# Retiming of the start phase, the first two FFN units' weight loads and sums, and the interleaved modulation columns

A Trainium2 kernel in Tile, reviewed for correctness before it was run.

## The reference

~~~python
import math
import jax, jax.numpy as jnp
from jax import lax
import numpy as np
D_MODEL = 1024
BATCH = 1
SEQ = 1024
DEPTH = 2
MIX_W = D_MODEL
SSD_HEAD_DIM = 64
SSD_INNER = MIX_W // 2
SSD_HEADS = SSD_INNER // SSD_HEAD_DIM
SSD_GROUPS = 2
SSD_HPG = SSD_HEADS // SSD_GROUPS
SSD_STATE = 128
SSD_CONV_K = 4
SSD_CHUNK = 256
SSD_CONV_CH = SSD_INNER + 2 * SSD_GROUPS * SSD_STATE
SSD_PROJ_W = SSD_INNER + SSD_CONV_CH + SSD_HEADS
POOL_W = MIX_W // 4
POOL_WINDOWS = (2, 4, 8, 16)
POOL_GROUPS = len(POOL_WINDOWS)
POOL_CH = POOL_W // POOL_GROUPS
ATT_HEAD_DIM = 64
ATT_W = MIX_W - SSD_INNER - POOL_W
ATT_HEADS = ATT_W // ATT_HEAD_DIM
ATT_PATTERNS = ((128, 1), (512, 4), (2048, 16))
ATT_BLOCK = 128
ROT_DIM = ATT_HEAD_DIM // 4
ROPE_THETA = 500000.0
IN_W = SSD_PROJ_W + POOL_W + 3 * ATT_W
FFN_DIM = 2816
FFN_CONV_K = 3
NORM_EPS = 1e-6
kernel_name = "hybrid_ssd_pool_dilated_attn_trunk"
F32 = jnp.float32
def rmsnorm(x, g):
    xf = x.astype(F32)
    y = xf * lax.rsqrt(jnp.mean(xf * xf, axis=-1, keepdims=True) + NORM_EPS)
    return (y * g.astype(F32)).astype(x.dtype)
def causal_dwconv(x, w, b):
    k, ch = w.shape
    y = lax.conv_general_dilated(x, w.astype(x.dtype)[:, None, :], window_strides=(1,),
                                 padding=[(k - 1, 0)], dimension_numbers=("NWC", "WIO", "NWC"),
                                 feature_group_count=ch)
    return y + b.astype(x.dtype)
def ssd_chunked(xs, da, bm, cm):
    b, s, g, j, p = xs.shape
    n = bm.shape[-1]
    pad = (-s) % SSD_CHUNK
    sp = s + pad
    nc = sp // SSD_CHUNK
    q = SSD_CHUNK
    xs = jnp.pad(xs, ((0, 0), (0, pad), (0, 0), (0, 0), (0, 0))).reshape(b, nc, q, g, j, p)
    da = jnp.pad(da, ((0, 0), (0, pad), (0, 0), (0, 0))).reshape(b, nc, q, g, j)
    bm = jnp.pad(bm, ((0, 0), (0, pad), (0, 0), (0, 0))).reshape(b, nc, q, g, n)
    cm = jnp.pad(cm, ((0, 0), (0, pad), (0, 0), (0, 0))).reshape(b, nc, q, g, n)
    a_cum = jnp.cumsum(da, axis=2)
    acs = jnp.moveaxis(a_cum, 2, -1)
    seg = acs[..., :, None] - acs[..., None, :]
    causal = jnp.tril(jnp.ones((q, q), dtype=bool))
    lmat = jnp.exp(jnp.where(causal, seg, -jnp.inf))
    cb = jnp.einsum("bclgn,bcsgn->bcgls", cm, bm)
    y_diag = jnp.einsum("bcgjls,bcsgjp->bclgjp", cb[:, :, :, None] * lmat, xs)
    decay_states = jnp.exp(a_cum[:, :, -1:] - a_cum)
    states = jnp.einsum("bclgn,bclgj,bclgjp->bcgjpn", bm, decay_states, xs)
    chunk_decay = jnp.exp(a_cum[:, :, -1])
    def step(h, inp):
        st, dec = inp
        return h * dec[..., None, None] + st, h
    h0 = jnp.zeros((b, g, j, p, n), xs.dtype)
    _, h_in = lax.scan(step, h0, (jnp.moveaxis(states, 1, 0), jnp.moveaxis(chunk_decay, 1, 0)))
    h_in = jnp.moveaxis(h_in, 0, 1)
    y_off = jnp.einsum("bclgn,bcgjpn,bclgj->bclgjp", cm, h_in, jnp.exp(a_cum))
    return (y_diag + y_off).reshape(b, sp, g, j, p)[:, :s]
def ssd_mixer(p_in, conv_w, conv_b, dt_bias, a_log, d_skip, norm_g):
    b, s, _ = p_in.shape
    z = p_in[..., :SSD_INNER].astype(F32)
    xbc = p_in[..., SSD_INNER:SSD_INNER + SSD_CONV_CH]
    dt = p_in[..., SSD_INNER + SSD_CONV_CH:].astype(F32)
    xbc = jax.nn.silu(causal_dwconv(xbc, conv_w, conv_b)).astype(F32)
    xs = xbc[..., :SSD_INNER].reshape(b, s, SSD_GROUPS, SSD_HPG, SSD_HEAD_DIM)
    bm = xbc[..., SSD_INNER:SSD_INNER + SSD_GROUPS * SSD_STATE].reshape(b, s, SSD_GROUPS, SSD_STATE)
    cm = xbc[..., SSD_INNER + SSD_GROUPS * SSD_STATE:].reshape(b, s, SSD_GROUPS, SSD_STATE)
    dt = jax.nn.softplus(dt + dt_bias.astype(F32)).reshape(b, s, SSD_GROUPS, SSD_HPG)
    a = -jnp.exp(a_log.astype(F32)).reshape(SSD_GROUPS, SSD_HPG)
    y = ssd_chunked(xs * dt[..., None], dt * a, bm, cm)
    y = y + d_skip.astype(F32).reshape(SSD_GROUPS, SSD_HPG, 1) * xs
    y = y.reshape(b, s, SSD_GROUPS, SSD_HPG * SSD_HEAD_DIM) * jax.nn.silu(z).reshape(b, s, SSD_GROUPS, -1)
    y = y * lax.rsqrt(jnp.mean(y * y, axis=-1, keepdims=True) + NORM_EPS)
    y = y * norm_g.astype(F32).reshape(SSD_GROUPS, -1)
    return y.reshape(b, s, SSD_INNER)
def pool_mixer(u, pool_w, pool_scale):
    b, s, _ = u.shape
    u = u.astype(F32).reshape(b, s, POOL_GROUPS, POOL_CH)
    cs = jnp.cumsum(u, axis=1)
    outs = []
    for gi, w in enumerate(POOL_WINDOWS):
        cg = cs[:, :, gi]
        lag = jnp.pad(cg, ((0, 0), (w, 0), (0, 0)))[:, :s]
        cnt = jnp.minimum(jnp.arange(1, s + 1), w).astype(F32)[None, :, None]
        outs.append((cg - lag) / cnt)
    pooled = jnp.stack(outs, axis=2)
    y = jnp.einsum("bsgc,gcd->bsgd", pooled - u, pool_w.astype(F32))
    return y.reshape(b, s, POOL_W) * pool_scale.astype(F32)
def partial_rope(t, cos, sin):
    half = ROT_DIM // 2
    t1, t2 = t[..., :half], t[..., half:ROT_DIM]
    c, s = cos[:, :, None], sin[:, :, None]
    return jnp.concatenate([t1 * c - t2 * s, t2 * c + t1 * s, t[..., ROT_DIM:]], axis=-1)
def dilated_branch(q, k, v, window, dilation):
    b, s, h, e = q.shape
    L = s // dilation
    steps = window // dilation
    n_prev = -(-steps // ATT_BLOCK)
    nb = -(-L // ATT_BLOCK)
    lp = nb * ATT_BLOCK
    def strided(t):
        t = t.reshape(b, L, dilation, h, e).transpose(0, 2, 3, 1, 4)
        t = jnp.pad(t, ((0, 0), (0, 0), (0, 0), (0, lp - L), (0, 0)))
        return t.reshape(b, dilation, h, nb, ATT_BLOCK, e)
    def band(t):
        tp = jnp.pad(t, ((0, 0), (0, 0), (0, 0), (n_prev, 0), (0, 0), (0, 0)))
        return jnp.concatenate([tp[:, :, :, j:j + nb] for j in range(n_prev + 1)], axis=4)
    qb, kb, vb = strided(q), strided(k), strided(v)
    kband, vband = band(kb), band(vb)
    sc = jnp.einsum("bdhnqe,bdhnke->bdhnqk", qb, kband) * (e ** -0.5)
    qi = jnp.arange(ATT_BLOCK)[:, None] + n_prev * ATT_BLOCK
    kj = jnp.arange((n_prev + 1) * ATT_BLOCK)[None, :]
    rel = qi - kj
    kpos = jnp.arange(nb)[:, None, None] * ATT_BLOCK + kj[None] - n_prev * ATT_BLOCK
    valid = (rel >= 0) & (rel <= steps) & (kpos >= 0)
    sc = jnp.where(valid, sc, -jnp.inf)
    m = jnp.max(sc, axis=-1, keepdims=True)
    p = jnp.exp(sc - m)
    l = jnp.sum(p, axis=-1)
    o = jnp.einsum("bdhnqk,bdhnke->bdhnqe", p, vband) / l[..., None]
    lse = m[..., 0] + jnp.log(l)
    o = o.reshape(b, dilation, h, lp, e)[:, :, :, :L].transpose(0, 3, 1, 2, 4).reshape(b, s, h, e)
    lse = lse.reshape(b, dilation, h, lp)[..., :L].transpose(0, 3, 1, 2).reshape(b, s, h)
    return o, lse
def dilated_attention(qkv, cos, sin):
    b, s, _ = qkv.shape
    qkv = qkv.astype(F32)
    q = partial_rope(qkv[..., :ATT_W].reshape(b, s, ATT_HEADS, ATT_HEAD_DIM), cos, sin)
    k = partial_rope(qkv[..., ATT_W:2 * ATT_W].reshape(b, s, ATT_HEADS, ATT_HEAD_DIM), cos, sin)
    v = qkv[..., 2 * ATT_W:].reshape(b, s, ATT_HEADS, ATT_HEAD_DIM)
    outs, lses = [], []
    for window, dilation in ATT_PATTERNS:
        o, lse = dilated_branch(q, k, v, window, dilation)
        outs.append(o)
        lses.append(lse)
    wts = jax.nn.softmax(jnp.stack(lses, axis=0), axis=0)
    o = jnp.einsum("rbsh,rbshe->bshe", wts, jnp.stack(outs, axis=0))
    return o.reshape(b, s, ATT_W)
def conv_ffn(h, up, conv_w, conv_b, down):
    hid = causal_dwconv(h @ up, conv_w, conv_b)
    g, u = jnp.split(hid, 2, axis=-1)
    return (jax.nn.silu(g) * u) @ down
def setup_inputs(seed: int = 0) -> dict:
    key = jax.random.key(seed)
    ks = jax.random.split(key, 24)
    nrm = lambda k, shape, scale: jax.random.normal(k, shape, F32) * scale
    dt = jnp.exp(jax.random.uniform(ks[9], (DEPTH, SSD_HEADS), F32) * (math.log(0.1) - math.log(0.001))
                 + math.log(0.001))
    return {
        "x": nrm(ks[0], (BATCH, SEQ, D_MODEL), 1.0),
        "c": nrm(ks[1], (BATCH, D_MODEL), 1.0),
        "positions": (jax.random.randint(ks[2], (BATCH, 1), 0, 1024, jnp.int32)
                      + jnp.arange(SEQ, dtype=jnp.int32)[None, :]),
        "ada_w": nrm(ks[3], (DEPTH, D_MODEL, 6 * D_MODEL), 0.5 * D_MODEL ** -0.5),
        "ada_b": nrm(ks[4], (DEPTH, 6 * D_MODEL), 0.02),
        "norm1_g": 1.0 + nrm(ks[5], (DEPTH, D_MODEL), 0.02),
        "w_in": nrm(ks[6], (DEPTH, D_MODEL, IN_W), D_MODEL ** -0.5),
        "ssd_conv_w": nrm(ks[7], (DEPTH, SSD_CONV_K, SSD_CONV_CH), SSD_CONV_K ** -0.5),
        "ssd_conv_b": nrm(ks[8], (DEPTH, SSD_CONV_CH), 0.02),
        "ssd_dt_bias": dt + jnp.log(-jnp.expm1(-dt)),
        "ssd_a_log": jnp.log(jax.random.uniform(ks[10], (DEPTH, SSD_HEADS), F32, 1.0, 16.0)),
        "ssd_d": 1.0 + nrm(ks[11], (DEPTH, SSD_HEADS), 0.02),
        "ssd_norm_g": 1.0 + nrm(ks[12], (DEPTH, SSD_INNER), 0.02),
        "pool_w": nrm(ks[13], (DEPTH, POOL_GROUPS, POOL_CH, POOL_CH), POOL_CH ** -0.5),
        "pool_scale": 1.0 + nrm(ks[14], (DEPTH, POOL_W), 0.02),
        "w_out": nrm(ks[15], (DEPTH, MIX_W, D_MODEL), MIX_W ** -0.5),
        "norm2_g": 1.0 + nrm(ks[16], (DEPTH, D_MODEL), 0.02),
        "ffn_up": nrm(ks[17], (DEPTH, D_MODEL, 2 * FFN_DIM), D_MODEL ** -0.5),
        "ffn_conv_w": nrm(ks[18], (DEPTH, FFN_CONV_K, 2 * FFN_DIM), FFN_CONV_K ** -0.5),
        "ffn_conv_b": nrm(ks[19], (DEPTH, 2 * FFN_DIM), 0.02),
        "ffn_down": nrm(ks[20], (DEPTH, FFN_DIM, D_MODEL), FFN_DIM ** -0.5),
        "final_g": 1.0 + nrm(ks[21], (D_MODEL,), 0.02),
    }
def reference(x, c, positions, ada_w, ada_b, norm1_g, w_in, ssd_conv_w, ssd_conv_b, ssd_dt_bias,
              ssd_a_log, ssd_d, ssd_norm_g, pool_w, pool_scale, w_out, norm2_g, ffn_up, ffn_conv_w,
              ffn_conv_b, ffn_down, final_g):
    inv_freq = ROPE_THETA ** (-jnp.arange(0, ROT_DIM, 2, dtype=F32) / ROT_DIM)
    ang = positions.astype(F32)[..., None] * inv_freq
    cos, sin = jnp.cos(ang), jnp.sin(ang)
    c_act = jax.nn.silu(c)
    a0 = SSD_PROJ_W
    a1 = SSD_PROJ_W + POOL_W
    for i in range(DEPTH):
        mod = (c_act @ ada_w[i] + ada_b[i])[:, None, :]
        sh1, sc1, g1, sh2, sc2, g2 = jnp.split(mod, 6, axis=-1)
        h = rmsnorm(x, norm1_g[i]) * (1.0 + sc1) + sh1
        proj = h @ w_in[i]
        y_ssd = ssd_mixer(proj[..., :a0], ssd_conv_w[i], ssd_conv_b[i], ssd_dt_bias[i],
                          ssd_a_log[i], ssd_d[i], ssd_norm_g[i])
        y_pool = pool_mixer(proj[..., a0:a1], pool_w[i], pool_scale[i])
        y_att = dilated_attention(proj[..., a1:], cos, sin)
        mix = jnp.concatenate([y_ssd, y_pool, y_att], axis=-1).astype(x.dtype)
        x = x + g2.dtype.type(1) * g1 * (mix @ w_out[i]) if False else x + g1 * (mix @ w_out[i])
        h = rmsnorm(x, norm2_g[i]) * (1.0 + sc2) + sh2
        x = x + g2 * conv_ffn(h, ffn_up[i], ffn_conv_w[i], ffn_conv_b[i], ffn_down[i])
    return rmsnorm(x, final_g)
_drawn_inputs = setup_inputs
def setup_inputs(seed=0):
    import zlib
    import numpy as np
    out = dict(_drawn_inputs(seed))
    spreads = {}
    factors = {'norm1_g': 5.718,
     'ssd_conv_b': 29.745,
     'ssd_d': 64.0,
     'ssd_norm_g': 48.961,
     'pool_scale': 8.0,
     'norm2_g': 6.903,
     'ffn_conv_b': 7.22,
     'final_g': 7.428}
    for name, (base, spread) in spreads.items():
        noise = np.random.default_rng([zlib.crc32(name.encode()), seed]).standard_normal(out[name].shape)
        drawn = base * np.exp(spread * noise) if base else spread * noise
        out[name] = __import__('jax').numpy.asarray(drawn.astype(out[name].dtype))
    for name, factor in factors.items():
        out[name] = (out[name] * factor).astype(out[name].dtype)
    return out
~~~

## The kernel before

This version passed the check below.

Parts that the change does not touch are left out, as marked.

~~~python
import math
from contextlib import ExitStack
import concourse.bass as bass
import concourse.tile as tile
from concourse import mybir
from concourse._compat import with_exitstack
F32 = mybir.dt.float32
F32R = mybir.dt.float32r
I32 = mybir.dt.int32
AF = mybir.ActivationFunctionType
ALU = mybir.AluOpType
PSUM = bass.MemoryType.PSUM
T = 1024
D = 1024
L = 2
EPS = 1e-6
NFF = 22
GROUPS = (4, 4, 4, 4, 2, 4)
ORDER = ("a1 A1 B0 a1 A1 C0 a3 A1 a2 A2 X0 A2 a3 A1 a1 X1 A1 a2 b1 z0 b2 s1 A1 B1 A1 b1 s1 b2 s1 A1 s1 b2 z1 "
         "s1 A1 b1 s3 b4 C1 A2 s1 A1 X3 A1 X2 A3 u0 m1 t1 A2 m1 t1 A1 t1 u1 A1 z2 p0 p1 o t1 z3 t2 x q1 t2 y "
         "q3 n1 v0 q3 n1 q1 v1")
START = "x0 x1 c0 h0 w0 S0 S1 C0 R0 R1 H0 X0 M0 c1 h1 w1 C1 H1 N1"
WP4 = 8 * 132
RING = ("ex",) * 6 + ("pm", "pt") * 2 + ("xd", "bc", "th") * 2
CUTS = ((0, 512, 1024), (0, 512, 1024), (0, 512, 768, 1024))
_COLS = [("n1g", 8), ("n2g", 8), ("adab", 48), ("cw", 32), ("cb", 8), ("sng", 4), ("psc", 2),
         ("dsk", 4), ("dtb", 8), ("alog", 8)]
_OFF = {}
_n = 0
for _k, _w in _COLS:
    _OFF[_k] = _n
    _n += _w
NPAR = _n
CH_B = (4, 8)
CH_C = (5, 9)
CH_XS = (6, 7, 10, 11)
CH_Z = (12, 13, 14, 15)
CH_U = (16, 17)
@with_exitstack
def tile_trunk(ctx, tc, xT_d, c_d, ck_d, adas_d, pos_d, par_d, pff_d, fg_d, adaw_d, win_d, wv_d, poolw_d, wout_d, up_d, down2_d, down_d,
# ... lines 41 to 45 left out
    const = ctx.enter_context(tc.tile_pool(name="const", bufs=1))
    hp = ctx.enter_context(tc.tile_pool(name="hp", bufs=16))
    iop = ctx.enter_context(tc.tile_pool(name="iop", bufs=16))
    p4p = ctx.enter_context(tc.tile_pool(name="p4p", bufs=3))
    p2p = ctx.enter_context(tc.tile_pool(name="p2p", bufs=3))
    rawp = ctx.enter_context(tc.tile_pool(name="rawp", bufs=2))
    whp = ctx.enter_context(tc.tile_pool(name="whp", bufs=4))
    wlp = ctx.enter_context(tc.tile_pool(name="wlp", bufs=4))
    smp = ctx.enter_context(tc.tile_pool(name="smp", bufs=2))
    psA = ctx.enter_context(tc.tile_pool(name="psA", bufs=2, space=PSUM))
    psB = ctx.enter_context(tc.tile_pool(name="psB", bufs=4, space=PSUM))
    drp = ctx.enter_context(tc.tile_pool(name="drp", bufs=1, space=bass.MemoryType.DRAM))
    nosync = mybir.DependencyInfo(mybir.DependencyClass.NoSync, mybir.DependencyReason.DATA)
    sync = mybir.DependencyInfo(mybir.DependencyClass.Sync, mybir.DependencyReason.DATA)
    def after(ins, dep, info=nosync):
        if dep is not None:
            tc.add_manual_dep(ins.ins, dep.ins.name, info, reason="order of the phases")
        return ins
    def ht(name):
        return hp.tile([128, T], F32R, tag="h", name=name)
    def io(name, dt=F32):
        return iop.tile([128, T], dt, tag="io", name=name)
    def p4(name, dt=F32, n=T):
        return p4p.tile([128, WP4], dt, tag="p4", name=name)[:, 0:n]
    def p2(name, tag, bufs):
        return p2p.tile([128, 512], F32, tag=tag, name=name, bufs=bufs)
    def pa(name):
        return psA.tile([128, T], F32, tag="pa", name=name)
    def pb(name, tag):
        return psB.tile([128, 512], F32, tag=tag, name=name, bufs=2 if tag == "ps" else 1)
    def sm(name, n, tag=None, bufs=None):
        return smp.tile([128, n], F32, tag=tag or name, name=name, bufs=bufs or 1)
    HALF = (slice(0, 512), slice(512, 1024))
    PARTS = [[slice(a, b) for a, b in zip(p, p[1:])] for p in CUTS]
    ident = const.tile([128, 128], F32, name="ident")
    tri = const.tile([128, 128], F32, name="tri")
    ones = const.tile([128, 128], F32, name="ones")
    neg = const.tile([128, 512], F32, name="neg")
    crow = const.tile([128, 40], F32, name="crow")
    fg = const.tile([128, 8], F32, name="fg")
    eps = const.tile([128, 1], F32, name="eps")
    cact = const.tile([128, D], F32, name="cact")
    ccol = const.tile([128, 8], F32, name="ccol")
    par = [const.tile([128, NPAR], F32, name=f"par{l}") for l in range(L)]
    mod = [const.tile([128, 48], F32, name=f"mod{l}") for l in range(L)]
    mod2 = const.tile([128, 8], F32, name="mod2")
    acol = [const.tile([128, 16], F32, name=f"acol{l}") for l in range(L)]
    nc.gpsimd.memset(ones, 1.0)
    nc.gpsimd.memset(eps, EPS)
    nc.scalar.dma_start(ccol, ck_d)
    nc.scalar.dma_start(cact, c_d.to_broadcast([128, D]))
    nc.scalar.dma_start(par[0], par_d[0])
    nc.scalar.dma_start(ident, cmask_d[0, :, 0:128])
    def P(l, key, i=0, n=1):
        o = _OFF[key] + i
        return par[l][:, o:o + n]
    x = []
    act.activation(ccol, ccol, AF.Silu)
    act.activation(cact, cact, AF.Silu)
    def ada_col(l, j, take=None):
        for i in range(2):
            r = take("araw") if take else rawp.tile([128, 528], F32, tag="raw", name="araw")[:, 0:512]
            nc.sync.dma_start(r, adaw_d[l, j, :, HALF[i]])
            dve.scalar_tensor_tensor(r, r, 1.0, cact[:, HALF[i]], ALU.mult, ALU.mult,
                                     accum_out=mod[l][:, j:j + 1] if i == 0 else mod2[:, j % 8:j % 8 + 1])
        if j % 8 == 7:
            s = slice(j - 7, j + 1)
            dve.tensor_tensor(mod[l][:, s], mod[l][:, s], mod2, op=ALU.add)
            ada_fin(l, j // 8, 0, 8)
    def ada_fin(l, part, k, n):
        s = slice(part * 8 + k, part * 8 + k + n)
        dve.tensor_tensor(mod[l][:, s], mod[l][:, s], P(l, "adab", part * 8 + k, n), op=ALU.add)
        if part in (1, 4):
            w = (0 if part == 1 else 8) + k
            dve.scalar_tensor_tensor(acol[l][:, w:w + n], mod[l][:, s], 1.0,
                                     P(l, "n1g" if part == 1 else "n2g", k, n), ALU.add, ALU.mult)
    def wcast(raw, n):
        hi = whp.tile([128, 528], F32R, tag="wh", name="whi")
        lo = wlp.tile([128, 528], F32R, tag="wl", name="wlo")
        act.copy(hi[:, 0:n], raw)
        dve.tensor_tensor(lo[:, 0:n], raw, hi[:, 0:n].bitcast(F32), op=ALU.subtract)
        return hi, lo
    def wload(src, n):
        return [wcast(wraw(src[:, i * n:(i + 1) * n], n), n) for i in range(2)]
    def vweights(l):
        return wload(wv_d[l, 0], 528) + wload(wv_d[l, 1], 528)
    def table(dep):
        return after(nc.scalar.preload_act_table_set("natural_log_exp_and_others"), dep)
    def rstd_from(ss_ps, n, out, tmp, tab):
        after(act.activation(out, ss_ps, AF.Ln, bias=eps, scale=1.0 / n), tab)
        act.activation(out, out, AF.Exp, scale=-0.5)
        dve.scalar_tensor_tensor(tmp, out, -0.5 / n, out, ALU.mult, ALU.mult)
        dve.scalar_tensor_tensor(tmp, ss_ps, n * EPS, tmp, ALU.add, ALU.mult)
        dve.scalar_tensor_tensor(out, tmp, 1.5, out, ALU.add, ALU.mult)
    def square_add(acc, t, first, eng=dve):
        if first:
            return act.activation(acc, t, AF.Square)
        sq = p2("sq", "nh", 3)[:, 0:acc.shape[-1]]
        r = act.activation(sq, t, AF.Square)
        eng.tensor_tensor(acc, acc, sq, op=ALU.add)
        return r
    def rstd(acc, n, tab):
        w = acc.shape[-1]
        ps = pb("ssps", "pt")[:, 0:w]
        mm(ps, ones, acc, start=True, stop=True)
        rs = p2("rs", "nr", 2)[:, 0:w]
        rstd_from(ps, n, rs, acc, tab)
        return rs
    def rstd_begin(acc, n, tag, tab):
        nb = acc.shape[-1] // 128
        ps = pa("ssps")[:, 0:512] if tag == "pa" else pb("ssps", tag)
        for b in range(nb):
            mm(ps[:, b:b + 1], acc[:, b * 128:(b + 1) * 128], ones[:, 0:1], start=True, stop=True)
        r, t = sm("rcol", 4, bufs=2), sm("rtmp", 4, bufs=2)
        rstd_from(ps[:, 0:nb], n, r[:, 0:nb], t[:, 0:nb], tab)
        return ps, r, nb
    def rstd_spread(ps, r, nb):
        for b in range(nb):
            spread_last[0] = mm(ps[:, b * 128:(b + 1) * 128], r[:, b:b + 1].to_broadcast([128, 128]), ident, start=True, stop=True)
        return ps[:, 0:nb * 128]
    spread_last = [None]
    def modulate(l, which, k, hs, rs, hi, lo):
        t = p2("ht", "nh", 3)[:, 0:rs.shape[-1]]
        dve.scalar_tensor_tensor(t, x[k][:, hs], acol[l][:, which * 8 + k:which * 8 + k + 1], rs, ALU.mult, ALU.mult)
        j = (24 if which else 0) + k
        shc = mod[l][:, j:j + 1]
        act.activation(hi[k][:, hs], t, AF.Identity, bias=shc)
        dve.scalar_tensor_tensor(lo[k][:, hs], t, shc, hi[k][:, hs].bitcast(F32), ALU.add, ALU.subtract)
    def htiles(name):
        t = [(ht(f"{name}h"), ht(f"{name}l")) for _ in range(8)]
        return [a for a, _ in t], [b for _, b in t]
    def gemm(ps, w, hi, lo, s, kk):
        n = len(w)
# ... lines 179 to 183 left out
    def cols(hi, lo, n):
        return [(hi[:, k * 128:(k + 1) * 128], lo[:, k * 128:(k + 1) * 128]) for k in range(n)]
    def chunk_w(src):
        return [w for hi, lo in wload(src, 512) for w in cols(hi, lo, 4)]
    def proj_half(w, ps, hi, lo, hf):
        gemm(ps[:, HALF[hf]], w, hi, lo, HALF[hf], range(8))
    def proj(src, hi, lo, name, begun=None):
        if begun:
            w, ps = begun
        else:
            w, ps = chunk_w(src), pa(name)
            proj_half(w, ps, hi, lo, 0)
        proj_half(w, ps, hi, lo, 1)
        return ps
    def wspare(raw, p4s):
# ... lines 199 to 201 left out
        else:
            hi, lo = [p2p.tile([128, 512], F32R, tag="th", name="wkeep", bufs=2)[:] for _ in range(2)]
# ... lines 204 to 206 left out
    def wraw(src, n):
        raw = rawp.tile([128, 528], F32, tag="raw", name="wraw")
        nc.sync.dma_start(raw[:, 0:n], src)
        return raw[:, 0:n]
    hh = htiles("h1")
    acc = p4("xacc")
    rs, wv0, rss = p4("xrs"), [], []
    scr, shr = [None, None], [None, None]
    def start(t):
# ... lines 216 to 218 left out
        if i == "x":
            for k in ks:
                x.append(io(f"x{k}"))
                nc.sync.dma_start(x[k], xT_d[k])
        elif i == "S":
            for k in ks:
                sq = p4("xsq") if k else acc
                xtab = act.activation(sq, x[k], AF.Square)
                if k:
                    dve.tensor_tensor(acc, acc, sq, op=ALU.add)
            if n:
                xtab = table(xtab)
        elif i == "c":
            if n == 1:
                scr[n] = [p2("sraw", t, m) for t, m in (("nh", 3),) * 3 + (("pm", 2),) * 2 + (("pt", 2),) * 2 + (("th", 2),)]
            else:
                scr[n] = [r[:, s] for r in [io("sraw") for _ in ks] for s in HALF]
            for j, r in enumerate(scr[n]):
                nc.sync.dma_start(r, adas_d[n * 4 + j // 2, :, HALF[j % 2]])
        elif i == "h":
            shr[n] = [io("araw") for _ in ks]
            for k in ks:
                nc.sync.dma_start(shr[n][k % 4], adaw_d[0, k])
        elif i == "w":
            wv0.extend(wload(wv_d[0, n], 528))
        elif i == "H":
            for k in ks:
                r = shr[n][k % 4]
                dve.scalar_tensor_tensor(r, r, 1.0, cact, ALU.mult, ALU.mult, accum_out=mod[0][:, k:k + 1])
                ada_fin(0, 0, k, 1)
        elif i == "C":
            row = pb("scrow", "ps")
            for j in range(8):
                mm(row[0:1], ccol[:, j:j + 1], scr[n][j], start=j == 0, stop=j == 7)
            rsb = p2("scr", "th", 2)
            act.copy(rsb[0:1], row[0:1])
            col = pb("sccol", "po")
            for j in range(4):
                mm(col[:, j:j + 1], rsb[0:1, j * 128:(j + 1) * 128], ones[0:1, 0:1], start=True, stop=True)
            act.copy(mod[0][:, 8 + n * 4:12 + n * 4], col[:, 0:4])
            ada_fin(0, 1, n * 4, 4)
        elif i == "R":
            if n == 0:
                rss.extend(rstd_begin(acc[:, HALF[hf]], D, ("pt", "pa")[hf], xtab) for hf in range(2))
            else:
                for hf in range(2):
                    act.copy(rs[:, HALF[hf]], rstd_spread(*rss[hf]))
        elif i == "X":
            for k in ks:
                dve.tensor_tensor(x[k], x[k], rs, op=ALU.mult)
        elif i == "M":
            for k in ks:
                t = p4("xt")
                act.activation(t, x[k], AF.Identity, scale=acol[0][:, k:k + 1], bias=mod[0][:, k:k + 1])
                act.copy(hh[0][k], t)
                last = dve.tensor_tensor(hh[1][k], t, hh[0][k].bitcast(F32), op=ALU.subtract)
        else:
            for k in ks:
                t = p4("xt")
                shc = mod[0][:, k:k + 1]
                dve.scalar_tensor_tensor(t, x[k], acol[0][:, k:k + 1], rs, ALU.mult, ALU.mult)
                act.activation(hh[0][k], t, AF.Identity, bias=shc)
                last = dve.scalar_tensor_tensor(hh[1][k], t, shc, hh[0][k].bitcast(F32), ALU.add, ALU.subtract)
    last = xtab = None
    for t in START.split():
        start(t)
    nc.scalar.dma_start(crow, crow_d)
    posi = smp.tile([128, 64], I32, tag="dtsp", name="posi", bufs=1)
    nc.scalar.dma_start(posi, pos_d)
    trig_d = drp.tile([2, 8, 2, T], F32, name="trig_d")
    rope_d = drp.tile([128, T], F32, name="rope_d")
# ... lines 290 to 293 left out
    x_d = drp.tile([8, 128, T], F32, name="x_d")
    def rope_table(dep):
# ... lines 296 to 298 left out
        rr = sm("angr", 64, tag="rc")
        after(dve.tensor_copy(ang, posi), last)
        dve.tensor_scalar(ang, ang, crow[:, 0:1], None, op0=ALU.mult)
        MAGIC = 1.5 * 2.0 ** 23
# ... lines 303 to 310 left out
        PI_ = 3.1415925
# ... lines 312 to 345 left out
    def layer(l, hi, lo, end, st):
# ... lines 347 to 356 left out
        def rope(j):
            R = p4("R")
# ... lines 359 to 388 left out
        VX = io("VX")
        vx = VX[:].rearrange("p (r n) -> p r n", r=4)
        v_d = drp.tile([T, 256], F32, name=f"v_d{l}")
# ... lines 392 to 396 left out
        def vdiag(j):
            VY = io("VY")
# ... lines 399 to 437 left out
        acs_d = drp.tile([8, 2, 512], F32, name=f"acs_d{l}")
# ... lines 439 to 473 left out
        def attention(j):
            qq, kk, ql = stack(j)
            vy = vdiag(j)
            OF, OT, OL = p4("OF", n=WP4), p4("OT", n=WP4), p4("OL", n=WP4)
# ... lines 478 to 483 left out
            for r in range(4):
                S = pb("S", "ps")
                P = p2("P", "pm", 2)
# ... lines 487 to 497 left out
                PT = p2("PT", "pt", 2)
                act.copy(PT, tp)
                O = pb("O", "po")
# ... lines 501 to 508 left out
            o_d = drp.tile([T, 132], F32, name=f"o_d{l}{j}")
# ... lines 510 to 512 left out
            for i in range(8):
                k0, n = max(i - 1, 0) * 128, min(i + 1, 2) * 128
                qs = slice(i * 128, i * 128 + 128)
                S = pb("S", "ps")
                P = p2("P", "pm", 2)
# ... lines 518 to 527 left out
                PT = p2("PT", "pt", 2)
                act.copy(PT[:, 0:2 * n], tp[:, 0:2 * n])
                O = pb("O", "po")
# ... lines 531 to 539 left out
            M = sm("M", 16).rearrange("p (b h) -> p b h", h=2)
            W = sm("W", 32).rearrange("p (i b h) -> p i b h", i=2, h=2)
            Z = sm("Z", 32).rearrange("p (i b h) -> p i b h", i=2, h=2)
# ... lines 543 to 584 left out
        def ssd_chunk(g, c, Bt, Ct, xs, H):
# ... lines 586 to 592 left out
            cb = smp.tile([128, 256], F32, tag="cb", name="cb", bufs=2)
            dve.tensor_tensor(cb[:, 0:128], pr[:, 0:128], tri, op=ALU.mult)
            act.copy(cb[:, 128:256], pr[:, 128:256])
            xd = smp.tile([128, 2, 4, 64], F32, tag="xd", name="xd", bufs=2)
            p4h = pr[:, 256:512].rearrange("p (h e) -> p h e", h=4)
            dve.tensor_tensor(xd[:, 0], p4h, dt3[:, c, h4].unsqueeze(2).to_broadcast([128, 4, 64]), op=ALU.mult)
            bc = smp.tile([128, 512], F32, tag="bc", name="bc", bufs=2)
            nc.gpsimd.dma_start(bc, acs_d[c, g:g + 1].to_broadcast([128, 512]))
            bc4 = bc[:].rearrange("p (j h n) -> p j h n", j=2, h=2)
            E = p2("E", "nr", 2)
# ... lines 603 to 615 left out
            if c < 7:
# ... lines 617 to 619 left out
                Hn = smp.tile([128, 256], F32, tag="H", name=f"H{g}", bufs=2)
# ... lines 621 to 644 left out
        def ssd_norm(g):
            Y = xs[2 * g:2 * g + 2]
            for j in range(2):
                dve.scalar_tensor_tensor(Y[j], Y[j], 0.5, z[g * 2 + j], ALU.mult, ALU.mult)
            for hf in range(2):
# ... lines 650 to 656 left out
                yield
        def split(src, h_, l_, halves=(0, 1)):
            for hf in halves:
                act.copy(h_[:, HALF[hf]], src[:, HALF[hf]])
# ... lines 661 to 667 left out
        def pool(cc, u):
            s = p4("ps0")
            act.copy(s[:, 0:1], u[:, 0:1])
            dve.tensor_tensor(s[:, 1:T], u[:, 1:T], u[:, 0:T - 1], op=ALU.add)
            def dbl(src, w, p0):
                o = p4("ps1")
                act.copy(o[p0:128, 0:w], src[p0:128, 0:w])
# ... lines 675 to 704 left out
        def ssd(g):
            H = None
            for c in range(8):
                H = ssd_chunk(g, c, Bt[g], Ct[g], xs[2 * g:2 * g + 2], H)
                yield
        def project(t):
# ... lines 711 to 719 left out
            else:
                us[g] = pool_in(g)
        def take(it, n):
            for _ in range(n):
                next(it, None)
        steps = {"a": attention(0), "b": attention(1), "s": ssd(0), "t": ssd(1), "m": ssd_norm(0), "n": ssd_norm(1)}
        pl, x = [], []
        for t in ORDER.split():
            if t[0] in "BCXzu":
                project(t)
            elif t[0] == "A":
                for _ in range(int(t[1:])):
                    if todo:
                        ada_col(0, todo.pop(0))
            elif t[0] in steps:
                take(steps[t[0]], int(t[1:]))
            elif t == "x":
                for k in range(8):
                    x.append(io(f"xx{l}_{k}"))
                    nc.scalar.dma_start(x[k], x_src[k])
            elif t[0] == "p":
                pl.append(pool(int(t[1]), us[int(t[1])]))
            elif t == "o":
                sp = [split(o, ht("oh"), ht("ol")) for o in oT]
                steps["q"] = accum_group(wout_d[l, 0], pl + sp, 16, l)
            elif t == "y":
                yh = [io("yh", F32R) for _ in range(4)]
                yl = [io("yl", F32R) for _ in range(2)] + [ht("yl") for _ in range(2)]
# ... lines 748 to 753 left out
    def ffn(l, ys, end):
        nonlocal x
        xf_d = drp.tile([8, 128, T], F32, name=f"xf_d{l}")
        act_d = [drp.tile([128, T], F32, name=f"act_d{l}_{f}") for f in range(NFF)]
        H0, H1 = HALF
        dsh = sm("dsh", 4)
        dve.tensor_tensor(dsh, mod[l][:, 28:32], mod[l][:, 24:28], op=ALU.subtract)
        acol2 = lambda k: acol[l][:, 8 + k:9 + k]
        sh2 = lambda k: mod[l][:, 24 + k:25 + k]
        ops = {n: [None] * 4 for n in ("B11", "B21", "B22", "T1", "T2", "T3", "T4")}
        ring = [0]
        def wr(name, dt=F32):
            ring[0] += 1
            t = RING[(ring[0] - 1) % len(RING)]
            return (smp if t in ("xd", "bc") else p2p).tile([128, 512], dt, tag=t, name=name, bufs=RING.count(t))[:]
        def both(t):
            return t[:, H0], t[:, H1]
        def store(k, hs):
            nc.scalar.dma_start(xf_d[k, :, hs], x[k][:, hs])
# ... lines 773 to 786 left out
        def others(rs):
            for k in range(8):
                t = x[k][:, H1]
                dve.scalar_tensor_tensor(t, t, acol2(k), rs, ALU.mult, ALU.mult)
                if k < 4:
                    nc.gpsimd.tensor_tensor(x[k][:, H0], t, x[k][:, H0], op=ALU.subtract)
            t2 = [r[:, h] for r in (p4("T2"), p4("T2")) for h in HALF]
            for j in range(4):
                dve.scalar_tensor_tensor(t2[j], x[j + 4][:, H1], sh2(j + 4), x[j][:, H0], ALU.add, ALU.subtract)
                h24, l24 = ht("T24h"), ht("T24l")
                ops["T2"][j], ops["T4"][j] = zip(both(h24), both(l24))
                hl(*ops["T2"][j], t2[j], True)
            yield "T2"
            for j in range(4):
                h13, l13 = io("T13h", F32R), io("T13l", F32R)
                ops["T1"][j], ops["T3"][j] = zip(both(h13), both(l13))
                hl(*ops["T1"][j], x[j][:, H0], True)
            yield "T1"
            for j in range(4):
                t12 = x[j][:, H1]
                dve.scalar_tensor_tensor(t12, x[j + 4][:, H1], dsh[:, j:j + 1], t12, ALU.add, ALU.subtract)
                hl(*ops["T3"][j], t12)
            yield "T3"
            b22 = [io("B22", F32R) for _ in range(4)]
            for j in range(4):
                t21 = x[j + 4][:, H0]
                dve.scalar_tensor_tensor(t21, t21, sh2(j + 4), t2[j], ALU.add, ALU.subtract)
                hl(*ops["T4"][j], t21, True)
            yield "T4"
            for j in range(4):
                t22 = x[j + 4][:, H1]
                h_, l_ = ops["B22"][j] = both(b22[j])
                b22_last[0] = act.activation(h_, t22, AF.Identity, bias=sh2(j + 4))
# ... lines 820 to 823 left out
        def second_half(hs, rs):
            steps.append(others(rs))
        def ready(name):
            while name not in made:
                made.add(next(steps[0]))
        def product(ps, raw, name, first, dep=None, w=None):
            ready(name)
            if not w:
                with tc.high_priority():
                    w = wcast(raw, 512)
            wh, wl = w
            for k in range(4):
                c = slice(k * 128, k * 128 + 128)
                h_, l_ = ops[name][k]
                after(mm(ps, wh[:, c], h_, start=first and k == 0, stop=False, skip_group_check=not first), dep)
                mm(ps, wh[:, c], l_, start=False, stop=False, skip_group_check=not first)
                mm(ps, wl[:, c], h_, start=False, stop=k == 3, skip_group_check=not first)
        pas = {}
        def chain(f):
            i = f // 4 * 2 + f % 2
            if i not in pas:
                pas[i] = pa("px")
            return pas[i][:, HALF[f // 2 % 2]]
        units = {}
        class Unit:
            pass
        def up_w(name, c, i, dep=None):
            t = wr(name)
            after(nc.sync.dma_start(t, up_d[l, c, :, HALF[i]]), dep, sync)
            return t
        FIRST = ((0, 0), (0, 1), (1, 0), (1, 1), (2, 0), (3, 0), (2, 1))
        def begin():
            for i, (f, second) in enumerate(FIRST):
                raw, w = wraw(up_d[l, f, :, HALF[second]], 512), None
                if i > 3:
                    w = wr("wkeep", F32R), wr("wkeep", F32R)
                    hl(*w, raw)
                if not second:
                    units.setdefault(f, Unit()).X = chain(f)
                    product(units[f].X, raw, "B11", True, spread_last[0] if i == 3 else None, w)
                else:
                    units[f].V1 = pb("pv", ("ps", "ps", "po")[f])
                    product(units[f].V1, raw, "B21", True, spread_last[0] if i == 3 else None, w)
        pending = []
        def sums(part, n):
            if part and pending and n < 7:
                pending.pop(0)()
                if n == 6:
                    while pending:
                        pending.pop(0)()
        def prepare(f):
            u = units.setdefault(f, Unit())
            dep = group_last[0] if f < 2 else None
            def plus(t, src):
                add = lambda: nc.gpsimd.dma_start(t, src, accum_op=ALU.add)
                if f < 2:
                    pending.append(add)
                else:
                    add()
            if f > 3:
                u.A11 = up_w("A11", f, 0)
            u.S1 = up_w("S1", NFF + f, 0, dep)
            u.S2 = up_w("S2", f, 0, dep)
            u.S3 = up_w("S3", f, 0, dep)
            plus(u.S1, up_d[l, NFF + f, :, HALF[1]])
            plus(u.S3, up_d[l, NFF + f, :, HALF[0]])
            plus(u.S2, u.S1)
            u.A22 = up_w("A22", NFF + f, 1, dep)
            if f > 2:
                u.A12 = up_w("A12", f, 1)
            u.S4 = up_w("S4", f, 1, dep)
            plus(u.S4, u.S2)
        def evict(t, ps):
            with tc.high_priority():
                act.copy(t, ps)
            return t
        def add(t, ps, s, dep=None):
            with tc.high_priority():
                after(dve.tensor_tensor(t, ps, s, op=ALU.add), dep)
        def p1(f):
            u = units[f]
            if not hasattr(u, "X"):
                u.X = chain(f)
                product(u.X, u.A11, "B11", True)
            u.s1 = evict(p2("s1", "nh", 3), u.X)
        def p6(f):
            u = units[f]
            product(u.X, u.S2, "T2", False)
            u.U2 = evict(p2("U2", "nr", 2), u.X)
        def p7(f):
            u = units[f]
            product(u.X, u.S3, "T3", False)
            u.U3 = evict(p2("U3", "nh", 3), u.X)
        def p4_(f):
            u = units[f]
            product(u.X, u.A22, "T4", False)
            evict(u.U[:, H0], u.X)
        def p2_(f):
            u = units[f]
            if not hasattr(u, "V1"):
                u.V1 = pb("pv", ("ps", "po")[f % 2])
                product(u.V1, u.A12, "B21", True)
        def p5(f):
            u = units[f]
            u.V = pb("pv", ("pt", "ps", "ps", "pt")[f] if f < 4 else ("ps", "pt")[f % 2])
            product(u.V, u.S1, "T1", True)
            if f == 1:
                ready("B22")
            u.G, u.U = io("G"), io("U")
            add(u.G[:, H0], u.V1, u.s1, b22_last[0] if f == 1 else None)
        def p5_end(f):
            u = units[f]
            add(u.U[:, H1], u.V, u.U3, b22_last[0] if f == 1 else None)
        def p3(f):
            u = units[f]
            product(u.V, u.S4, "B22", False)
            add(u.G[:, H1], u.V, u.U2)
        def unit(f):
            if f == 0:
# ... lines 943 to 956 left out
            if f < NFF:
                prepare(f)
                p1(f)
            p4_(f - 1)
# ... lines 961 to 970 left out
                p5_end(f)
        def conv(t, cc, name):
            acc = p4(name)
            act.activation(acc, t, AF.Identity, bias=pff[:, 132 + cc:133 + cc], scale=pff[:, 88 + cc:89 + cc])
            for s in (1, 2):
                dve.scalar_tensor_tensor(acc[:, s:T], t[:, 0:T - s], pff[:, (2 - s) * 44 + cc:(2 - s) * 44 + cc + 1],
                                         acc[:, s:T], ALU.mult, ALU.add)
            return acc
        pff = sm("pff", 176)
        nc.scalar.dma_start(pff, pff_d[l])
        minus = pff[:, 0:132].rearrange("p (s c) -> p s c", s=3)[:, :, NFF:2 * NFF]
        dve.tensor_scalar(minus, minus, -1.0, None, op0=ALU.mult)
        prepare(0)
        prepare(1)
        accum_last(wout_d[l, 1], ys, 16, l, None, PARTS[0], first_half, begin, second_half, store, sums)
        todo = [(0, 40 + k) for k in range(8)] + [(1, p * 8 + k) for p in (1, 0, 2, 4, 3, 5) for k in range(8)] if l == 0 else []
        def ada(n, take=None):
            for _ in range(n):
                if todo:
                    ada_col(*todo.pop(0), take)
        def acts(fs, pool):
            out = []
            for f in fs:
                h_, l_ = pool("ah"), pool("al")
                for hs in HALF:
                    raw = wr("raw")
                    nc.sync.dma_start(raw, act_d[f][:, hs])
                    act.copy(h_[:, hs], raw)
                    dve.tensor_tensor(l_[:, hs], raw, h_[:, hs].bitcast(F32), op=ALU.subtract)
                out.append((h_, l_))
            return out
        si = None
        def finish(f):
            nonlocal si
            p = units.pop(f)
            g = conv(p.G, f, "fg")
            u = conv(p.U, NFF + f, "fu")
            si = act.activation(g, g, AF.Silu)
            dve.tensor_tensor(g, g, u, op=ALU.mult)
            (nc.sync if f < NFF - 2 else nc.gpsimd).dma_start(act_d[f], g)
        for f in range(NFF + 1):
            if f == NFF:
                pre = [wraw(down_d[l, 0, n], 512) for n in (0, 1)]
                m0 = acts(range(GROUPS[0]), ht)
            unit(f)
            if 6 < f < 19:
                ada(1)
        finish(NFF - 1)
        x = []
        for k in range(8):
            x.append(io(f"xd{l}_{k}"))
            nc.sync.dma_start(x[k], xf_d[k])
        f0 = 0
        for g, n in enumerate(GROUPS):
            fs = range(f0, f0 + n)
            f0 += n
            if g == len(GROUPS) - 1:
                accum_last(down_d[l, g - 1], acts(fs, lambda m: io(m, F32R)), 40, l, si, *end)
            else:
                m = acts(fs, ht) if g else m0
                for i, _ in enumerate(accum_group(down_d[l, g] if n == 4 else down2_d[l], m, 40, l, () if g else pre)):
                    if g:
                        ada(1 + (n > 2 and i % 2), wr)
    cnt_, group_last = [0], [None]
    def accum(ps, n, hs, gcol, l):
        dve.scalar_tensor_tensor(x[n][:, hs], ps, mod[l][:, gcol + n:gcol + n + 1], x[n][:, hs],
                                 ALU.mult, ALU.add)
    def acc_ps():
        cnt_[0] += 1
        return pb("dn", ("ps", "ps", "po")[cnt_[0] % 3])
    def wquad(src, n, kept, m=4, raw=None):
        raw = wraw(src[n], m * 128) if raw is None else raw
        return wspare(raw, n < 7) if kept and n > 3 else cols(*wcast(raw, m * 128), m)
    def accum_group(src, m, gcol, l, raws=()):
        mh, ml = zip(*m)
        for n in range(8):
            w = wquad(src, n, False, len(m), raws[n] if n < len(raws) else None)
            ps = pa("dq")
            for hs in HALF:
                gemm(ps[:, hs], w, mh, ml, hs, range(len(m)))
            group_last[0] = dve.scalar_tensor_tensor(x[n], ps, mod[l][:, gcol + n:gcol + n + 1], x[n], ALU.mult, ALU.add)
            yield
    def accum_last(src, m, gcol, l, dep, parts, then, early, rest=None, store=None, sums=None):
        mh, ml = zip(*m)
        tab = table(dep)
        w, done = [], None
        for hs in parts:
            acc = p2("acc", "nr", 2)[:, 0:hs.stop - hs.start]
            for n in range(8):
                if not done:
                    w.append(wquad(src, n, True))
                elif early:
                    then(n, *done)
                ps = acc_ps()[:, 0:hs.stop - hs.start]
                gemm(ps, w[n], mh, ml, hs, range(4))
                accum(ps, n, hs, gcol, l)
                if store:
                    store(n, hs)
                square_add(acc, x[n][:, hs], n == 0, nc.gpsimd if rest and n < 7 else dve)
                if sums:
                    sums(hs.start, n)
                if done and not early:
                    then(n, *done)
            done = hs, rstd_spread(*rstd_begin(acc, D, "pt", tab))
        if early:
            early()
        if rest:
            rest(*done)
        else:
            for n in range(8):
                then(n, *done)
    def final(k, hs, rs):
        t = x[k][:, hs]
# ... lines 1084 to 1086 left out
    for l in range(L):
        if l + 1 < L:
            nxt, nst = [], {}
            def mod1(k, hs, rs):
                if not nxt:
                    nxt.extend(htiles("h1"))
                modulate(l + 1, 0, k, hs, rs, *nxt)
            def first_mixer():
# ... lines 1095 to 1097 left out
                for ch in range(2):
                    w = [c for i in range(2) for c in wspare(wraw(win_d[n, ch, :, HALF[i]], 512), ch + i < 2)]
                    nst[ch] = (w, pa("qk0"))
                    proj_half(*nst[ch], *nxt, 0)
# ... lines 1102 to 1107 left out
_OUT = "out_dram"
def _constants():
# ... lines 1110 to 1119 left out
    for t, w in ((0, 64), (1, 192)):
        q, k = 128 * t + i[:, None], np.arange(w)[None, :]
        c = (q - k <= 128).astype(np.float64) + ((q - k) % 4 == 0)
        fars.append(np.where(q // 32 - k // 32 >= 2, c, 0.0))
    n = np.concatenate([n] + fars, 1)
    m[1, :, 0:512] = np.where(n > 0, 8.0 * np.log(np.maximum(n, 1.0)), -1e30)
# ... lines 1126 to 1133 left out
def layout(i):
# ... lines 1135 to 1142 left out
    o["pos"] = con(np.tile(a["positions"].reshape(16, 64), (8, 1)))
# ... lines 1144 to 1146 left out
    for l in range(L):
        put = lambda k, v: par[l].__setitem__((slice(None), slice(_OFF[k], _OFF[k] + v.shape[1])), v)
        put("n1g", col(a["norm1_g"][l], 8))
        put("n2g", col(a["norm2_g"][l], 8))
# ... lines 1151 to 1167 left out
    cols = np.concatenate([s + (rot if i < 4 else np.arange(128)) for i, s in enumerate(st)])
    kn = lambda m, n: m.reshape(L, 8, 128, n, 128).transpose(0, 3, 2, 1, 4)
    o["win"] = con(kn(w[:, :, cols], 18)).reshape(L, 18, 128, 1024)
    vcol = np.concatenate([np.arange(v0, v0 + 256), np.arange(1536, 1544)])
    o["wv"] = con(w[:, :, vcol].reshape(L, 2, 4, 128, 264).transpose(0, 1, 3, 2, 4)).reshape(L, 2, 128, 1056)
    pw = np.zeros((L, 2, 128, 128), np.float32)
    for g in range(4):
        s = slice(64 * (g % 2), 64 * (g % 2) + 64)
        pw[:, g // 2, s, s] = a["pool_w"][:, g]
    o["poolw"] = pw
    four = lambda m, n: con(m.reshape(L, n, 4, 128, 8, 128).transpose(0, 1, 4, 3, 2, 5)).reshape(L, n, 8, 128, 512)
    o["wout"] = con(four(a["w_out"], 2)[:, ::-1])
    o["up"] = con(kn(a["ffn_up"], 44)).reshape(L, 44, 128, 1024)
# ... lines 1181 to 1185 left out
def kernel(**inputs):
# ... lines 1187 to 1190 left out
    for name, v in layout(inputs).items():
        arrays[f"in_{name}"] = v
        args.append(nc.dram_tensor(f"in_{name}", v.shape, mybir.dt.from_np(v.dtype), kind="ExternalInput").ap())
    args.append(nc.dram_tensor(_OUT, (8, 128, T), F32, kind="ExternalOutput").ap())
# ... lines 1195 to 1200 left out
~~~

## The change

The change retimes work without altering any arithmetic. The start phase takes the norm statistics and the scaling of the first four x tiles before the scale row and shift columns. The first two FFN units' weight loads move into the first half of the output projection, behind its seventh row. Their accumulating DMAs are issued at fixed rows of the second half, queued behind the square sums on the Pool engine. The modulation columns computed during the FFN loop are ordered behind the latest gate product on the Vector engine.

~~~diff
--- before.py
+++ after.py
@@ -18,9 +18,9 @@
 GROUPS = (4, 4, 4, 4, 2, 4)
 ORDER = ("a1 A1 B0 a1 A1 C0 a3 A1 a2 A2 X0 A2 a3 A1 a1 X1 A1 a2 b1 z0 b2 s1 A1 B1 A1 b1 s1 b2 s1 A1 s1 b2 z1 "
          "s1 A1 b1 s3 b4 C1 A2 s1 A1 X3 A1 X2 A3 u0 m1 t1 A2 m1 t1 A1 t1 u1 A1 z2 p0 p1 o t1 z3 t2 x q1 t2 y "
          "q3 n1 v0 q3 n1 q1 v1")
-START = "x0 x1 c0 h0 w0 S0 S1 C0 R0 R1 H0 X0 M0 c1 h1 w1 C1 H1 N1"
+START = "x0 x1 c0 h0 w0 S0 S1 R0 R1 X0 C0 H0 M0 c1 h1 w1 C1 H1 N1"
 WP4 = 8 * 132
 RING = ("ex",) * 6 + ("pm", "pt") * 2 + ("xd", "bc", "th") * 2
 CUTS = ((0, 512, 1024), (0, 512, 1024), (0, 512, 768, 1024))
 _COLS = [("n1g", 8), ("n2g", 8), ("adab", 48), ("cw", 32), ("cb", 8), ("sng", 4), ("psc", 2),
@@ -101,14 +101,14 @@
         return par[l][:, o:o + n]
     x = []
     act.activation(ccol, ccol, AF.Silu)
     act.activation(cact, cact, AF.Silu)
-    def ada_col(l, j, take=None):
+    def ada_col(l, j, take=None, dep=None):
         for i in range(2):
             r = take("araw") if take else rawp.tile([128, 528], F32, tag="raw", name="araw")[:, 0:512]
             nc.sync.dma_start(r, adaw_d[l, j, :, HALF[i]])
-            dve.scalar_tensor_tensor(r, r, 1.0, cact[:, HALF[i]], ALU.mult, ALU.mult,
-                                     accum_out=mod[l][:, j:j + 1] if i == 0 else mod2[:, j % 8:j % 8 + 1])
+            after(dve.scalar_tensor_tensor(r, r, 1.0, cact[:, HALF[i]], ALU.mult, ALU.mult,
+                                           accum_out=mod[l][:, j:j + 1] if i == 0 else mod2[:, j % 8:j % 8 + 1]), dep)
         if j % 8 == 7:
             s = slice(j - 7, j + 1)
             dve.tensor_tensor(mod[l][:, s], mod[l][:, s], mod2, op=ALU.add)
             ada_fin(l, j // 8, 0, 8)
@@ -141,9 +141,9 @@
         if first:
             return act.activation(acc, t, AF.Square)
         sq = p2("sq", "nh", 3)[:, 0:acc.shape[-1]]
         r = act.activation(sq, t, AF.Square)
-        eng.tensor_tensor(acc, acc, sq, op=ALU.add)
+        square_last[0] = eng.tensor_tensor(acc, acc, sq, op=ALU.add)
         return r
     def rstd(acc, n, tab):
         w = acc.shape[-1]
         ps = pb("ssps", "pt")[:, 0:w]
@@ -162,9 +162,9 @@
     def rstd_spread(ps, r, nb):
         for b in range(nb):
             spread_last[0] = mm(ps[:, b * 128:(b + 1) * 128], r[:, b:b + 1].to_broadcast([128, 128]), ident, start=True, stop=True)
         return ps[:, 0:nb * 128]
-    spread_last = [None]
+    spread_last, square_last = [None], [None]
     def modulate(l, which, k, hs, rs, hi, lo):
         t = p2("ht", "nh", 3)[:, 0:rs.shape[-1]]
         dve.scalar_tensor_tensor(t, x[k][:, hs], acol[l][:, which * 8 + k:which * 8 + k + 1], rs, ALU.mult, ALU.mult)
         j = (24 if which else 0) + k
@@ -863,24 +863,24 @@
                     product(units[f].X, raw, "B11", True, spread_last[0] if i == 3 else None, w)
                 else:
                     units[f].V1 = pb("pv", ("ps", "ps", "po")[f])
                     product(units[f].V1, raw, "B21", True, spread_last[0] if i == 3 else None, w)
-        pending = []
-        def sums(part, n):
-            if part and pending and n < 7:
-                pending.pop(0)()
-                if n == 6:
-                    while pending:
-                        pending.pop(0)()
-        def prepare(f):
+        def sums(part, n, row, sq):
+            if not part and n == 6:
+                for f in (0, 1):
+                    prepare(f, row)
+            elif part and n in (2, 4, 6):
+                for f in (0, 1):
+                    for t, src in units[f].sums[{2: slice(0, 2), 4: slice(2, 3), 6: slice(3, 4)}[n]]:
+                        after(nc.gpsimd.dma_start(t, src, accum_op=ALU.add), sq)
+        def prepare(f, dep=None):
             u = units.setdefault(f, Unit())
-            dep = group_last[0] if f < 2 else None
+            u.sums = []
             def plus(t, src):
-                add = lambda: nc.gpsimd.dma_start(t, src, accum_op=ALU.add)
                 if f < 2:
-                    pending.append(add)
+                    u.sums.append((t, src))
                 else:
-                    add()
+                    nc.gpsimd.dma_start(t, src, accum_op=ALU.add)
             if f > 3:
                 u.A11 = up_w("A11", f, 0)
             u.S1 = up_w("S1", NFF + f, 0, dep)
             u.S2 = up_w("S2", f, 0, dep)
@@ -979,16 +979,14 @@
         pff = sm("pff", 176)
         nc.scalar.dma_start(pff, pff_d[l])
         minus = pff[:, 0:132].rearrange("p (s c) -> p s c", s=3)[:, :, NFF:2 * NFF]
         dve.tensor_scalar(minus, minus, -1.0, None, op0=ALU.mult)
-        prepare(0)
-        prepare(1)
         accum_last(wout_d[l, 1], ys, 16, l, None, PARTS[0], first_half, begin, second_half, store, sums)
         todo = [(0, 40 + k) for k in range(8)] + [(1, p * 8 + k) for p in (1, 0, 2, 4, 3, 5) for k in range(8)] if l == 0 else []
         def ada(n, take=None):
             for _ in range(n):
                 if todo:
-                    ada_col(*todo.pop(0), take)
+                    ada_col(*todo.pop(0), take, None if take else fg_last[0])
         def acts(fs, pool):
             out = []
             for f in fs:
                 h_, l_ = pool("ah"), pool("al")
@@ -998,16 +996,16 @@
                     act.copy(h_[:, hs], raw)
                     dve.tensor_tensor(l_[:, hs], raw, h_[:, hs].bitcast(F32), op=ALU.subtract)
                 out.append((h_, l_))
             return out
-        si = None
+        si, fg_last = None, [None]
         def finish(f):
             nonlocal si
             p = units.pop(f)
             g = conv(p.G, f, "fg")
             u = conv(p.U, NFF + f, "fu")
             si = act.activation(g, g, AF.Silu)
-            dve.tensor_tensor(g, g, u, op=ALU.mult)
+            fg_last[0] = dve.tensor_tensor(g, g, u, op=ALU.mult)
             (nc.sync if f < NFF - 2 else nc.gpsimd).dma_start(act_d[f], g)
         for f in range(NFF + 1):
             if f == NFF:
                 pre = [wraw(down_d[l, 0, n], 512) for n in (0, 1)]
@@ -1032,9 +1030,9 @@
                     if g:
                         ada(1 + (n > 2 and i % 2), wr)
     cnt_, group_last = [0], [None]
     def accum(ps, n, hs, gcol, l):
-        dve.scalar_tensor_tensor(x[n][:, hs], ps, mod[l][:, gcol + n:gcol + n + 1], x[n][:, hs],
+        return dve.scalar_tensor_tensor(x[n][:, hs], ps, mod[l][:, gcol + n:gcol + n + 1], x[n][:, hs],
                                  ALU.mult, ALU.add)
     def acc_ps():
         cnt_[0] += 1
         return pb("dn", ("ps", "ps", "po")[cnt_[0] % 3])
@@ -1062,14 +1060,14 @@
                 elif early:
                     then(n, *done)
                 ps = acc_ps()[:, 0:hs.stop - hs.start]
                 gemm(ps, w[n], mh, ml, hs, range(4))
-                accum(ps, n, hs, gcol, l)
+                row = accum(ps, n, hs, gcol, l)
                 if store:
                     store(n, hs)
                 square_add(acc, x[n][:, hs], n == 0, nc.gpsimd if rest and n < 7 else dve)
                 if sums:
-                    sums(hs.start, n)
+                    sums(hs.start, n, row, square_last[0])
                 if done and not early:
                     then(n, *done)
             done = hs, rstd_spread(*rstd_begin(acc, D, "pt", tab))
         if early:
~~~

## The check

The check is the build for the chip, then a run in the instruction-level simulator with its race detector on. The run must end, and the outputs must be finite and agree with the reference within bounds. The ways it can end:

A. it passes
B. a data race: two accesses to the same memory (SBUF, PSUM or DRAM) that nothing orders, a PSUM bank conflict among them
C. a semaphore race: a wait that different increments can meet, or an increment or clear that is not ordered with a wait and can change what the wait sees
D. deadlock or hang: instructions wait on each other for ever, whether the build finds the cycle, the simulator stops, or the run times out
E. NaN or inf turns up in an output or on the way
F. wrong values: finite, but they differ from the reference by more than the check allows
G. a read of memory that was never written or still holds another tile's data, or an access out of bounds
H. the build refuses the kernel: no space, an operand or instruction that the hardware rules do not allow, or a check of the builder such as low-precision accumulation
I. the chip stops the program with an error

## The review, before the run

**Weight sums of units 0 and 1 (highest risk).**
- `prepare` now runs from `sums(hs.start, n, row, square_last[0])` at part 0, `n == 6`. `PARTS[0]` has starts 0 and 512, so it runs once, before any part 1 call reads `units[f].sums`.
- For `f < 2` the list is S1+=, S3+=, S2+=S1, S4+=S2. The slices `0:2`, `2:3` and `3:4` at n = 2, 4, 6 issue all four, once per unit. That is eight DMAs, as before.
- S1 is complete before S2 reads it in program order, and S2 before S4. Tile tracks these as read-after-write and emits the waits. The new `after(..., sq)` edge is NoSync between a Pool compute and a Pool-issued DMA. The two share no bytes, so it cannot stand in for a needed wait.
- `square_last[0]` is set at n = 2, 4, 6, because only n = 0 takes the early return. The engine there is `nc.gpsimd`, since `rest` is given and n < 7.

**Ring slots.**
- Each `prepare` for f < 2 takes five `wr` tiles (S1, S2, S3, A22, S4), ten in all. They take `RING[0..9]`: six `ex`, then pm, pt, pm, pt.
- The visible code of `accum_last` for part 0, n = 0..6 uses nr, nh, p4, raw, wh and wl, and never `wr`. The ring position is therefore unchanged, and the six `wkeep` tiles of `begin` still take xd, bc, th, xd, bc, th.
- `wspare` puts row 7's kept weights in both `th` slots. They come before `begin`'s `th` tiles in both versions and are released by the last gemm of part 1.

**Deadlock through the new Sync edge.**
- `up_w` waits for `row`, the DVE accumulate of part 0, n = 6. That instruction needs raw and weight 6, loaded earlier on the SP queue.
- Row 7's `wraw` may queue behind the held loads, but row 6 does not need it. The loads depend on nothing in part 1, so the Pool DMAs that wait for them cannot close a cycle with the squares.

**`ada_col` edge.**
- The edge points at an earlier DVE instruction and is NoSync on one engine. `fg_last` is defined before the loop that calls `ada`, and `after` accepts None.
- A column holds both `raw` slots until the gate product is done. That product needs G, U, p4 and ring tiles, never a later raw tile. `pre` at `f == NFF` simply queues behind. Calls with `take=wr` pass None.

**Start order.**
- R0 needs only `acc`, `xtab`, `ones` and `eps`, all ready after S1. R1 writes `rs` and X0 reads it. M0 still follows C0, H0 and X0, so `acol`, `mod` and the scaled x are ready.
- X0 scales tiles 0..3 only, and N1 still uses `rs` for 4..7, so nothing is scaled twice.
- The p4 first-write order (acc, xsq, rs, xt) is unchanged with three slots. R uses PSUM tags pt and pa; C uses ps and po. Banks remain 4 + 4 = 8.
- The io pool holds 8 x, 4 sraw and 4 araw, sixteen in total. h1 still comes after C0 and H0, which free eight.

**Python scope, shapes and numerics.**
- `accum` now returns its instruction. `square_last` lives in the outer function and is defined before any call. `prepare` is defined after `sums` but before the call.
- Operands, dtypes and tile sizes are untouched. The sums add the same terms in the same order, so there is no new rounding and no unwritten read.

**Least trusted place:** the moved `prepare` call, because it depends on slot order in shared tags and some users of those tags are not shown. Both old and new positions lie after the whole mixer and before `first_half` and `begin`, which closes that suspicion.

A 92%, B 2%, C 1%, D 2%, E 0.5%, F 1%, G 0.5%, H 0.8%, I 0.2%.

Forecast: A

## The result

The version passed the check. It also gave the right result on a Trainium2 chip.

## Which parts matter

Each of these was run through the same check:

- the change without its part at lines 109 to 145 (from `dve.scalar_tensor_tensor(r, r, 1.0, cact[:, HALF[i]], ALU.mult, ALU.mu`) of the kernel before: passed the check

## Why

**Sums of units 0 and 1.** Each unit owes four accumulating DMAs, filed by `plus` in the order S1, S3, S2, S4. The map `{2: slice(0, 2), 4: slice(2, 3), 6: slice(3, 4)}` issues 2 + 1 + 1 of them per unit, eight in all, each once.

`plus(u.S2, u.S1)` reads what `plus(u.S1, ...)` wrote, and S4 reads S2 in turn. Code order keeps that chain, and the waits come from the tile accesses themselves. A slice such as `slice(0, 1)` at n = 2 would drop the sum into S3 and give finite wrong values (not run).

**When the list exists.** `sums` calls `prepare` only for `not part and n == 6`. `PARTS[0]` starts at 0 and 512, so this happens once, before any call with part 512 reads `units[f].sums`. `units.setdefault` leaves the same object for `begin` to fill.

**Ring and slots.** The two `prepare` calls take ten ring tiles, six `ex` and then pm, pt, pm, pt. No shown code between the old and new places calls `wr`, so the six kept-weight tiles of `begin` still take xd, bc, th twice. Moving `prepare` past `begin` would have shifted the tag of each of these sixteen tiles (not run).

**The Sync edge.** The loads wait for `row`, the accumulate of part 0, n = 6. In code order the weights of row 6 are loaded before these held loads, and row 7's after them. Row 6 needs nothing queued behind the loads, so a delayed row 7 cannot come back as a cycle. Tying the loads to row 7's accumulate while they stay ahead of its weight load on the SP queue could have closed one (not run).

**The two NoSync edges.** One orders `ada_col`'s product behind `fg_last[0]`, the other the sum DMAs behind `square_last[0]`. The run without lines 109 to 145 drops both: `dep` is then ignored, and `square_last` stays `[None]`, which `after` accepts. That run passed, so the check does not depend on either edge; that version was not reported on a chip. The full version passed as well, so with them no cycle arises, over the two `raw` slots or elsewhere.

**Start order.** The new order is `R0 R1 X0 C0 H0 M0`. R1 writes `rs` before X0 reads it. C0 gives `acol` and H0 gives `mod` before M0 reads them. X0 scales only the first four tiles, and N1 still multiplies by `rs`, so nothing is scaled twice.

C0 uses PSUM tags ps and po, R0 uses pt and pa, and neither C0 nor H0 takes a p4 tile. The first-write order in each tag therefore holds. The sixteen `io` tiles are 8 x, 4 sraw and 4 araw, and h1 follows C0 and H0, which free eight. M0 ahead of H0 would have read `mod` unwritten (not run).

**Not settled.** No run shows the start order, the moved `prepare` or the replacement of `group_last[0]` by `row` one at a time. Whether any Sync edge is needed there was not tried. The lines of `unit` that are left out were not read. Nothing printed gives a time for either version.

## On a chip

This version gave the right result on a Trainium2 chip, so for that run the question is closed. The place that deserves most care on a chip is the accumulating DMAs: the Trainium skill, "DMA: Bandwidth & Descriptors", states that they read their destination and write it later with nothing holding the bytes in between. The chain S1, S2, S4 therefore rests on waits for completion, not on sharing the Pool queue.

## The review in hindsight

The forecast was right. The deciding steps were the count of the eight sum DMAs against the slices, the ring positions before and after the move, and the finding that row 6 needs nothing queued behind the held loads. The run with lines 109 to 145 left out supports its claim that the NoSync edge on the sums "cannot stand in for a needed wait".

There is one real gap. The review follows the new edge on `row` but never says what the removed `dep = group_last[0] if f < 2 else None` had guarded. It could have been closed from the code: the loads read `up_d`, an input, into fresh ring tiles whose earlier users are tracked by their accesses, so, by the lines shown, the old edge held the loads back without protecting data; no run tested this.

The statement that old and new positions both lie "after the whole mixer" rests partly on lines left out above.

## What to carry to other kernels

When a change moves or adds ordering edges, separate those that protect data from those that only shape the schedule; dropping an edge and running the check again gives evidence, as the run without the two NoSync edges did here, but a pass does not prove that the edge is unneeded, so also find in the code what orders the accesses without it. When allocations from a rotating ring move, list the tag of each tile before and after the move. When accumulating DMAs are issued in a new order, count them and check that each one reading another's result still follows it through a completion wait, since sharing a queue does not order a later read behind an earlier write.
